# A change to a kernel

A Trainium2 kernel in raw Bass. Each change is traced through the code before it is run; then its result is given, and at the end why.

## The inputs

From the reference program:

~~~python
D_MODEL = 1024
BATCH = 1
SEQ = 512
DEPTH = 2
GRID_W = 64
CTX_LEN = 256
N_MIXERS = 2
GLA_HEADS = 4
GLA_DK = D_MODEL // 2
GLA_DV = D_MODEL
GLA_DK_HEAD = GLA_DK // GLA_HEADS
GLA_DV_HEAD = GLA_DV // GLA_HEADS
GLA_LOW_RANK = 16
GLA_GATE_NORM = 16.0
GLA_CHUNK = 64
ROPE_BASE = 10000.0
NA_HEADS = 16
NA_HEAD_DIM = D_MODEL // NA_HEADS
NA_KH = 8
NA_KW = 16
D_FF = 2816
CONV_W = 3
EPS = 1e-6
BLOCK = 128
MLA_HEADS = 8
MLA_NOPE = 64
MLA_ROPE = 32
MLA_V = 64
MLA_Q_RANK = 384
MLA_KV_RANK = 256
SB_HEADS = 8
SB_DIM = 64
RET_HEADS = 8
RET_DK = 64
RET_DV = 64
BRANCH_WIDTH = 512
N_BRANCH = 3
D_FF_2 = 4 * D_MODEL
IN_SIZES = (MLA_Q_RANK, MLA_KV_RANK, MLA_ROPE,
            SB_HEADS * SB_DIM, SB_HEADS * SB_DIM, SB_HEADS * SB_DIM,
            RET_HEADS * RET_DK, RET_HEADS * RET_DK, RET_HEADS * RET_DV, RET_HEADS * RET_DV,
            N_BRANCH * D_MODEL)
D_IN = sum(IN_SIZES)
_drawn_inputs = setup_inputs
def setup_inputs(seed=0):
    out = dict(first_inputs(seed))
    for name, value in second_inputs(seed + 1).items():
        if name != "x":
            out[name + "_2"] = value
    return out
def setup_inputs(seed=0):
    import zlib
    import numpy as np
    out = dict(_drawn_inputs(seed))
    spreads = {}
    factors = {'norm1_g': 4.853,
     'norm2_g': 4.669,
     'ffn_conv_b': 7.171,
     'gla_a_b': 4.37,
     'gla_norm_g': 8.0,
     'na_rpb': 8.0,
     'norm_mix_g_2': 2.799,
     'mla_q_norm_g_2': 8.0,
     'mla_kv_norm_g_2': 8.0,
     'ret_norm_g_2': 6.805,
     'final_norm_g_2': 8.12,
     'norm_mlp_g_2': 5.118}
    for name, (base, spread) in spreads.items():
        noise = np.random.default_rng([zlib.crc32(name.encode()), seed]).standard_normal(out[name].shape)
        drawn = base * np.exp(spread * noise) if base else spread * noise
        out[name] = __import__('jax').numpy.asarray(drawn.astype(out[name].dtype))
    for name, factor in factors.items():
        out[name] = (out[name] * factor).astype(out[name].dtype)
    return out
~~~

## The kernel

This version passes the check below. Parts that the changes do not touch are left out, as marked.

~~~python
import itertools
import numpy as np
import concourse.bass as bass
from concourse import mybir
ALU = mybir.AluOpType
ACT = mybir.ActivationFunctionType
AX = mybir.AxisListType
F32 = mybir.dt.float32
F32R = mybir.dt.float32r
U8 = mybir.dt.uint8
I32 = mybir.dt.int32
D = 1024
T0, TC, TL = 768, 256, 512
FF = 2816
KB = 1024
CW = 1024
NR, NS, LOOK = 3, 3, 2
IN_OFF = [0, 384, 640, 672, 1184, 1696, 2208, 2720, 3232, 3744, 4256]
NEG = -1.0e30
SEGL, SEGC = (TC, TL), (0, TC)
SEGS = [SEGL, SEGC]
# ... lines 22 to 25 left out
class Line:
    def __init__(self, e, sem, at, real):
        self.e, self.sem, self.at, self.real, self.n, self.met, self.came = e, sem, at, real, 0, {}, {}
    def did(self, *name):
        self.n += 1
        self.at[name] = (self.sem, self.n)
        return self.sem
    def note(self, *name):
        self.at[name] = (self.sem, self.n)
    def lands(self, sem, *name):
        self.came[sem.name] = self.came.get(sem.name, 0) + 16
        self.at[name] = (sem, self.came[sem.name])
        return sem
    def wait_ge(self, *names):
        if not self.real:
            return
        most = {}
        for name in names:
            sem, value = self.at[name]
            if value > most.get(sem.name, (None, self.met.get(sem.name, 0)))[1]:
                most[sem.name] = (sem, value)
        for sem, value in most.values():
            self.e.wait_ge(sem, value)
            self.met[sem.name] = value
class Dry:
    def op(self, *args, **kw):
        return self
    matmul = transpose = activation = preload_act_table_set = tensor_tensor = tensor_scalar = op
    scalar_tensor_tensor = tensor_tensor_reduce = tensor_copy = tensor_reduce = reciprocal = op
# ... lines 55 to 64 stand in the diff
        for g in range(K // 256):
            S(name, idx, g * 256, 2, plain(c0, w), banks)
    def turns(n, width, first=0):
        return itertools.cycle([tuple(range(first + a, first + a + width)) for a in range(0, n, width)])
    V = (0, 1, 2, 3, 4, 5)
# ... lines 70 to 76 stand in the diff
            next(fill, None)
    def ffn(i, width, fill):
        turn = turns(6 if fill else 8, width)
        side = ada(fill)
        for half in range(2):
# ... lines 82 to 88 left out
            if half:
                turn = turns(6, width)
            for ct in range(8):
                b = next(turn)
                S("ffn_w_out", (i,), 1408 * half, 8, plain(128 * ct), b)
                S("ffn_w_out", (i,), 1408 * half + 1024, 3, plain(128 * ct), b)
# ... lines 95 to 102 stand in the diff
        S("gla_w_in", (0,), 0, 8, plain(128 * ct), next(turn))
        if ct:
            beside(side)
    S("gla_a_w1", (0,), 0, 8, [("c", 0, 32), ("z", 0, 96)], next(turn))
    beside(side)
    for cg in range(2):
# ... lines 109 to 111 left out
    turn = turns(4, 2)
    for ct in range(8):
# ... lines 114 to 116 left out
    turn = turns(6, 2)
    next(turn)
    for ct in range(8):
        S("gla_w_out", (0,), 0, 8, plain(128 * ct), next(turn))
    ffn(0, 2, FILL_FFN)
    turn = turns(8, 1)
    for ct in range(8):
        S("na_w_qkv", (0,), 0, 8, plain(128 * ct), next(turn))
    turn = turns(8, 2)
    for ct in range(8, 16):
        S("na_w_qkv", (0,), 0, 8, plain(128 * ct), next(turn))
    for cg in range(2):
        moving("na_w_qkv", (0,), D, 2048 + 512 * cg, 512, ((0, 1, 2, 3, 4, 5), (6, 7, 0, 1, 2, 3))[cg])
    turn = turns(6, 1)
    for ct in range(8):
        S("na_w_out", (0,), 0, 8, plain(128 * ct), next(turn))
    ffn(1, 1, [])
    for l in range(2):
        turn = turns(6, 1)
        for ct in range(5):
# ... lines 137 to 160 left out
        turn = turns(3, 1)
        for ct in range(8):
            if ct == 1:
                turn = turns(6, 1)
# ... lines 165 to 167 left out
        turn = turns(6, 1)
        for ct in range(8):
            S("w_out_2", (l,), 0, 8, plain(128 * ct), next(turn))
        turn = turns(8, 1)
        for half in range(2):
            for j in range(16):
                S("w_up_2", (l,), 0, 8, plain(2048 * half + 128 * j), next(turn))
            if half:
                turn = turns(6, 1)
            for ct in range(8):
# ... lines 178 to 184 stand in the diff
        at = 0
        for name, n in [("c", 8), ("c_ctx", 8), ("ada_b", 96), ("norm1_g", 16), ("norm2_g", 16), ("conv_w", 132),
# ... lines 187 to 193 left out
def shape_constants():
# ... lines 195 to 216 left out
    for n in range(1, 8):
        s_ = 1 << (7 - n)
        same = i // s_ == j // s_
        right = i // s_ % 2 == 1
        lc[:, 0, n] = same & np.where(right, j <= i, j > i)
# ... lines 222 to 229 stand in the diff
        if d % 32 < 16:
            pm[d + 16, d] = -1
# ... lines 232 to 252 left out
class Buf:
    def __init__(self, hi, lo):
# ... lines 255 to 267 stand in the diff
    out_written = nc.alloc_semaphore("out_written")
    BASE = 16512
    def at(name, shape, dt, off):
        return nc.alloc_sbuf_tensor_at(name, shape, dt, offset=BASE + int(off))
    def ring(name, n, off, shape=(128, TL), dt=F32):
        size = 4 * int(np.prod(shape[1:]))
        full = tuple(slice(None) for _ in shape)
        return [at(f"{name}{i}", list(shape), dt, off + size * i)[full] for i in range(n)]
    P0 = 46 * KB
    oC, oA, oX0, oV, oR, oT = (P0 + x * KB for x in (0, 24, 72, 96, 120, 144))
# ... lines 278 to 291 stand in the diff
    WLO = at("wlo", [128, NS, CW], F32R, 34 * KB)
    PS = [nc.alloc_psum_tensor(f"ps{i}", [128, 512], F32)[:, :] for i in range(8)]
    X = at("x", [128, 8, T0], F32, oC)
    XT, CTX = A["x_t"].rearrange("(k p) t -> p k t", p=128), A["ctx_t"].rearrange("(k p) t -> p k t", p=128)
    def col(name, i=0):
        a, _ = sm[name]
        return SMT[:, a + i:a + i + 1]
    def mod(i, part, v, k):
        return MOD[:, i, 8 * part + k, v:v + 1]
# ... lines 301 to 316 stand in the diff
        if (i, cg) < (0, 4):
            return [("modmm", 0, cg - 2)] if cg >= 2 else []
        return [("modmm", i, cg - 1) if cg else ("modmm", 0, 11)]
    NORM = [(ring(f"nrs{b}_", 1, oV + 8 * KB * b), ring(f"ntr{b}_", 3, oV + 2 * KB + 8 * KB * b)) for b in range(2)]
    QK = at("gqk", [128, 4, 2, T0], F32, oX0)
    Qt, Kt = QK[:, :, 0, :], QK[:, :, 1, :]
    Vt = at("gv", [128, 6, D], F32, oV)
    Rt = at("gr", [128, 8, T0], F32, oR)
# ... lines 325 to 334 stand in the diff
    ER = at("ge", [128, 3, 2, T0], F32, oA)
    XK = [at(f"gxk{i}", [128, T0], F32, oA + 18 * KB + 6 * KB * i) for i in range(2)]
    XQ = [at(f"gxq{i}", [128, T0], F32, oA + 21 * KB + 6 * KB * i) for i in range(2)]
    KTs = at("gkt", [128, 2, 6, 128], F32, oA + 30 * KB)
    Qes = [at(f"gqe{i}", [128, 2, T0], F32, o) for i, o in enumerate((oA + 36 * KB, 6 * KB))]
# ... lines 340 to 346 stand in the diff
    GM = at("gmask", [128, 7, 128], U8, 45 * KB)
    EBs = [at(f"geb{i}", [128, 2, 6], F32, 5 * KB + 800 + 64 * i) for i in range(2)]
    YH = at("gyh", [128, 8, T0], F32R, oR)
    YL = at("gyl", [128, 8, T0], F32R, oX0)
# ... lines 351 to 400 left out
    W = oR
# ... lines 402 to 464 left out
    def fence(name):
# ... lines 466 to 472 stand in the diff
            assert plan[i][0] == name, (plan[i], name)
            return i
        def bank(b, *by):
            q.wait_ge(*emptied.get(b, ()))
            emptied[b] = by
            return PS[b]
        def lin(name, V, ready, segs, parts=((8, 0),)):
            ps, job = None, None
            for pi, (kt, x0) in enumerate(parts):
# ... lines 482 to 485 left out
                q.wait_ge(("hi", i))
                for k in range(kt):
                    q.wait_ge(*ready(x0 + k))
                    for ti, (w, xs) in enumerate(((WHI, V.hi), (WHI, V.lo), (WLO, V.hi))):
                        if ti == 2:
                            q.wait_ge(("lo", i))
                        for si, (p, (c0, n)) in enumerate(zip(ps, segs)):
                            if pi == 0 and k == 0 and ti == 0:
                                bank(plan[i][6][si], ("ev", job, si))
                            m = e.matmul(p[:, 0:n], tiles(w, i)[:, k, :], xs[:, x0 + k, c0:c0 + n],
                                         start=pi == 0 and k == 0 and ti == 0, stop=i == job and k == kt - 1 and ti == 2,
                                         skip_group_check=True)
                m.then_inc(q.did("mm", i))
        def lin_part(i, V, ready, segs, k0, k1):
# ... lines 500 to 511 left out
            if k1 == 8:
                m.then_inc(q.did("mm", i))
        def lin_pair(names, V, ready, segs):
            js = [chunk(name) for name in names]
            ps = [[PS[b] for b in plan[i][6]] for i in js]
            for k in range(8):
                for i, p2 in zip(js, ps):
# ... lines 519 to 521 left out
                    q.wait_ge(("hi", i), *ready(k))
                    for ti, (w, xs) in enumerate(((WHI, V.hi), (WHI, V.lo), (WLO, V.hi))):
                        if ti == 2:
                            q.wait_ge(("lo", i))
                        for p, (c0, n) in zip(p2, segs):
                            m = e.matmul(p[:, 0:n], tiles(w, i)[:, k, :], xs[:, k, c0:c0 + n],
                                         start=k == 0 and ti == 0, stop=k == 7 and ti == 2, skip_group_check=True)
                    if k == 7:
                        m.then_inc(q.did("mm", i))
        def lin_tok(name, V, ready, chunks, tts, x0=0, beside=None):
# ... lines 532 to 538 stand in the diff
                    for k in range(2):
                        q.wait_ge(*ready(x0 + 2 * g + k))
                        for pi, (w, xs) in enumerate(((WHI, V.hi), (WHI, V.lo), (WLO, V.hi))):
                            m = e.matmul(p, xs[:, x0 + 2 * g + k, c0:c0 + 128], tiles(w, i)[:, k, :],
                                         start=g == 0 and k == 0 and pi == 0,
                                         stop=g == chunks - 1 and k == 1 and pi == 2, skip_group_check=True)
                m.then_inc(q.did("mm", i))
                if beside:
                    beside()
        def square_sum(S, k, n, p, start, stop, r=0, buf=1):
# ... lines 549 to 551 left out
        def stats_add(S, k, last, ctx=None):
            if last:
                p = bank(*stats_bank[S])
                q.wait_ge(("sqacc", S, last - 1) if last > 1 else ("sq", S, 0, 0), ("fix",))
                e.matmul(p, ONES, SQ[0], start=True, stop=False, skip_group_check=True).then_inc(q.did("sqmm", S, "acc"))
# ... lines 557 to 562 left out
        def with_stats(S, step, ctx=None, last=True):
# ... lines 564 to 567 left out
                    stats_add(S, ct - 1, None, ctx)
# ... lines 569 to 595 stand in the diff
            for g in range(4):
                ada_chunk(i, cg, g)
                yield
            yield
            ada_turn(i, cg, mb_bank)
            yield
        def ada_beside(fill):
            for n, (i, cg) in enumerate(fill):
                for g in range(4):
                    if n and g == 1:
                        ada_turn(*fill[n - 1], 7)
                    ada_chunk(i, cg, g)
                    yield
            ada_turn(*fill[-1], 7)
            yield
        def beside(side, n=1):
            for _ in range(n):
                next(side, None)
        k = 0
        for cg in range(4):
# ... lines 616 to 641 left out
        side = ada_beside(FILL_IN)
# ... lines 643 to 645 left out
        for ct in range(2, 8):
# ... lines 647 to 652 left out
        for cg in range(2):
            lin_tok("gla_w_in", H, hr, 4, TOK6, beside=lambda: beside(side))
        first = decays(0)
        for ct in range(8):
# ... lines 657 to 672 left out
        def rests(h):
            for b in range(3):
                p = bank(7 if b == 1 else b // 2, ("gkte", h, b))
                q.wait_ge(("ghi", h), ("glo", h), ("lc",))
                for o, d, c0, n in (((0, 0, 0, 4),), ((0, 0, 4, 2), (256, 1, 0, 2)), ((0, 1, 2, 4),))[b]:
                    for j, g in enumerate((GH, GL)):
                        m = e.matmul(p[:, o:o + 128 * n], LC[:, d, 8, :], g[h % 2][:, c0:c0 + n, d, :], start=j == 0, stop=j == 1,
                                     skip_group_check=True)
# ... lines 681 to 688 left out
        def diagonal(h):
            for s in range(2):
                p = bank(5 + s, ("gat0", h, s))
                q.wait_ge(("rope", h), ("rope", 4 + h))
                for c in range(3):
                    cc = slice(384 * s + 128 * c, 384 * s + 128 * c + 128)
                    m = e.matmul(p[:, 128 * c:128 * c + 128], Kt[:, h, cc], Qt[:, h, cc], start=True, stop=True,
                                 skip_group_check=True)
                m.then_inc(q.did("gqk", h, s))
        def scores(h, s_):
            l = s_.bit_length() - 1
            for s in range(2):
                p = bank(5 + s, ("gat", h, l, s))
                q.wait_ge(("gxk", h, l), ("gxq", h, l))
                for c in range(3):
                    cc = slice(384 * s + 128 * c, 384 * s + 128 * c + 128)
                    m = e.matmul(p[:, 128 * c:128 * c + 128], XK[l % 2][:, cc], XQ[l % 2][:, cc], start=True, stop=True,
                                 skip_group_check=True)
# ... lines 707 to 715 left out
        def outputs(h):
            for n in range(4):
# ... lines 718 to 720 left out
                for c in range(3):
# ... lines 722 to 728 left out
                    for j, (l_, r_) in enumerate(terms):
                        m = e.matmul(p[:, 128 * c:128 * c + 128], l_, r_, start=j == 0, stop=j == len(terms) - 1,
                                     skip_group_check=True)
# ... lines 732 to 783 left out
        for _ in outputs(3):
# ... lines 785 to 800 left out
        def conv_ffn(i, segs, side, fill):
            q.note(f"end_mix{i}", "pe")
            if i == 0:
                ready = h_ready("f0")
            else:
                ready = lambda k: [("nl", "f1l", k)]
            q.note(f"end_fnorm{i}", "pe")
            YF = Buf(FH[i], FL[i])
            S = f"ffn{i}"
            for half in range(2):
                for j in range(11):
                    if half == 0 and j == 0:
                        lin_pair(["ffn_w_in", "ffn_w_in"], H, ready, segs)
                    else:
                        lin("ffn_w_in", H, ready, segs)
                        if j:
                            beside(fill)
                        lin("ffn_w_in", H, ready, segs)
                    if half or j:
                        beside(fill)
                def y_of(k):
                    return [("fl", i, 11 * half + k, si) for si in range(len(segs))]
                def out_ct(ct):
                    lin("ffn_w_out", YF, y_of, segs, ((8, 0), (3, 8)))
                    if half:
                        next(side, None)
                    else:
                        beside(fill, 2)
                if half:
                    beside(fill)
                    with_stats(S, out_ct, True if i == 0 else None)
                else:
                    for ct in range(8):
                        out_ct(ct)
                    q.note("fhalf", i)
# ... lines 836 to 840 left out
        for ct in range(2, 8):
            lin("na_w_qkv", H, lr, [SEGL])
        hr = h_ready("n")
        for ct in range(8, 16):
            lin("na_w_qkv", H, hr, HALF)
        for cg in range(2):
# ... lines 847 to 899 left out
        for l in range(2):
# ... lines 901 to 1098 left out
            last = last_tiles()
# ... lines 1100 to 1130 left out
    def act_program(q):
        e = q.e
        count = itertools.count()
        made = itertools.count()
        table = [None]
        last = [-1]
        def high_half():
            j = last[0] = next(made)
            q.wait_ge(("raw", j), *([("mm", j - NS)] if j >= NS else []), *([("gom", 3, 1, 1)] if 0 < j - CORE < 3 else []))
            e.activation(flat(WHI, j), raw(j), ACT.Copy).then_inc(q.did("hi", j))
        def chunk(name, held=0, until=N):
            i = next(count)
            assert plan[i][0] == name, (plan[i], name)
            while last[0] < min(i - held + LOOK, until - 1, N - 1):
                high_half()
            return i
# ... lines 1147 to 1152 left out
        def norm_high(N_, stats, si, srcs, hi_of, mem, free, wid=D, bias=None, rbank=6):
# ... lines 1154 to 1156 left out
            q.wait_ge(("sqmm", stats, srcs - 1, si), ("small",), *free)
            e.activation(rs[:, 0:n], PS[rbank][:, 0:n], ACT.Ln, scale=1.0 / wid, bias=col("eps")
                         ).then_inc(q.did("ln", stats, si))
            q.wait_ge(("ln", stats, si))
            e.activation(rs[:, 0:n], rs[:, 0:n], ACT.Exp, scale=-0.5).then_inc(q.did("rs", N_))
            for k in range(srcs):
# ... lines 1163 to 1165 left out
                q.wait_ge(("nt", N_, k), *free)
                if bias is None:
                    e.activation(hi_of(k), t, ACT.Copy).then_inc(q.did("nh", N_, k))
                else:
                    e.activation(hi_of(k), t, ACT.Identity, bias=bias(k)).then_inc(q.did("nh", N_, k))
# ... lines 1171 to 1182 stand in the diff
            e.activation(SQ[buf][:, 0:n], src, ACT.Square).then_inc(q.did("sq", S, k, r))
        sq_by = [[], []]
        def stats_square(S, k, last_, srcs):
            for r, (src, ready) in enumerate(srcs):
# ... lines 1187 to 1192 left out
        def with_stats(S, step, ctx=False, high=None):
            def srcs(ct):
                own = [(lat(X, ct), [("x", S, ct, 0)])]
                return own + [(X[:, ct, 0:TC], [("x", S, ct, 1)])] if ctx else own
            for ct in range(8):
                step(ct)
                if ct:
                    stats_square(S, ct - 1, 7, srcs(ct - 1))
            if high:
                high(7)
            stats_square(S, 7, 7, srcs(7))
# ... lines 1204 to 1236 stand in the diff
            for si, (c0, n) in enumerate(HALF):
                q.wait_ge(("mm", i), *f0)
# ... lines 1239 to 1268 stand in the diff
        def decays(h):
            g = GT[h % 2]
# ... lines 1271 to 1281 left out
            e.activation(GH[h % 2][:, :, :, :].rearrange("p c d k -> p (c d k)"), g, ACT.Copy).then_inc(q.did("ghi", h))
            yield
        new = decays(0)
        for ct in range(8):
            i = chunk("gla_w_in", until=CORE + 1)
            other_table("silu")
            for si, (c0, n) in enumerate(HALF):
# ... lines 1289 to 1295 stand in the diff
        fa = fence("end_in")
        def exps(h, u, d):
# ... lines 1298 to 1300 left out
            for b in range(3):
                free = [("ge_free", *before)] if before else fa
                q.wait_ge(("gsum", h, u, d, b), *free)
# ... lines 1304 to 1323 left out
        def gate(h, s):
            c0, before = 384 * s, (h, s - 1) if s else (h - 1, 1)
            for e_ in range(2):
                free = fa if before[0] < 0 else [("glm", 3, 1, 1)] if (h, s) == (3, 1) else [("ggn", *before, 1), ("gnm", *before)]
# ... lines 1328 to 1341 left out
        for _ in new:
# ... lines 1343 to 1377 left out
        for _ in outputs(3):
# ... lines 1379 to 1386 left out
        def conv_ffn(i, segs, mixer, side, fill):
# ... lines 1388 to 1397 left out
            def gate_in(ia, n):
                for si, (c0, w) in enumerate(segs):
                    o = 1 if c0 == 0 else 259
                    q.wait_ge(("mm", ia), ("pad", i, n) if n < 2 else ("cv", i, n - 2, len(segs) - 1))
                    e.activation(PADS[n % 2][:, o:o + w], PS[plan[ia][6][si]][:, 0:w], ACT.Copy).then_inc(q.did("ev", ia, si))
# ... lines 1403 to 1405 left out
                    e.activation(c, c, ACT.Silu).then_inc(q.did("cs", i, n, si))
# ... lines 1407 to 1411 left out
            for half in range(2):
                for jj in range(11):
                    n = 11 * half + jj
                    if n == 0:
                        ia, iv = [chunk("ffn_w_in", m) for m in range(2)]
                        following = chunk("ffn_w_in")
                        gate_in(ia, n)
# ... lines 1419 to 1442 stand in the diff
            return lat(t, k).rearrange("p (c r) -> p r c", r=8)
# ... lines 1444 to 1448 left out
        def evac_q(i, ct):
            p = PS[plan[i][6][0]]
            q.wait_ge(("mm", i), *f)
            e.activation(NQ[:, ct, :], p, ACT.Copy, scale=0.125).then_inc(q.did("ev", i, 0))
# ... lines 1453 to 1455 left out
        for ct, i in enumerate(pair + [third]):
# ... lines 1457 to 1460 left out
        for ct in range(3, 8):
            evac_q(chunk("na_w_qkv"), ct)
        for ct in range(8):
# ... lines 1464 to 1468 left out
        for cg in range(2):
# ... lines 1470 to 1776 left out
    def dve_program(q):
        e = q.e
        count = itertools.count()
        last = [-1]
        def low_half():
            j = last[0] = last[0] + 1
            q.wait_ge(("hi", j), *([("mm", j - NS)] if j >= NS else []), *([("gom", 3, 1, 1)] if 0 < j - CORE < 3 else []))
            e.tensor_tensor(flat(WLO, j), raw(j), flat(WHI, j).bitcast(F32), ALU.subtract).then_inc(q.did("lo", j))
        def chunk(name, held=0, until=N):
            i = next(count)
            assert plan[i][0] == name, (plan[i], name)
            while last[0] < min(i - held + LOOK, until - 1, N - 1):
                low_half()
            return i
        def norm_low(N_, stats, srcs, x_of, scale, hi_of, lo_of, mem, free, bias=None):
# ... lines 1792 to 1796 left out
            def low(k):
                q.wait_ge(("nh", N_, k))
                if bias is None:
                    e.tensor_tensor(lo_of(k), tile(k), hi_of(k).bitcast(F32), ALU.subtract).then_inc(q.did("nl", N_, k))
                else:
                    e.scalar_tensor_tensor(lo_of(k), tile(k), bias(k), hi_of(k).bitcast(F32), ALU.add, ALU.subtract
                                           ).then_inc(q.did("nl", N_, k))
            for k in range(srcs):
                x, ready = x_of(k)
                q.wait_ge(("rs", N_), *ready, *free, *([("nl", N_, k - 3)] if k >= 3 else []))
                e.scalar_tensor_tensor(tr[k % 3][:, 0:n], x, scale(k), rs[:, 0:n], ALU.mult, ALU.mult
                                       ).then_inc(q.did("nt", N_, k))
                if k:
                    low(k - 1)
# ... lines 1811 to 1848 stand in the diff
                        ada_rows(i, cg, 6)
                    yield
            ada_add(*fill[-1], 7)
            yield
        def beside(side, n=1):
            for _ in range(n):
                next(side, None)
        def scale_cols(i, n):
            g0 = sm[("norm1_g", "norm2_g")[n]][0] + 8 * i
            for v in range(2):
                q.wait_ge(("mod", i, 6 * n + 3))
                e.scalar_tensor_tensor(ACOL[:, i, n, v, :], MOD[:, i, 24 * n + 8:24 * n + 16, v], 1.0, SMT[:, g0:g0 + 8],
                                       ALU.add, ALU.mult).then_inc(q.did("acol", i, n))
        for cg in range(4):
# ... lines 1863 to 1869 stand in the diff
            x = (Qt if ct < 4 else Kt)[:, ct % 4, TC:]
            q.wait_ge(("ropemm", ct), ("cg",), *(f0 if ct < 4 else [("rope", ct - 4)]))
            e.tensor_tensor(GTR[ct % 4], PS[4 + ct % 2], SIN, ALU.mult).then_inc(q.did("rtmp", ct))
            q.wait_ge(("rcos", ct), ("rtmp", ct))
            e.tensor_tensor(x, x, GTR[ct % 4], ALU.add).then_inc(q.did("rope", ct))
        def decays(h):
# ... lines 1876 to 1883 left out
            e.tensor_tensor(GL[h % 2][:, :, :, :].rearrange("p c d k -> p (c d k)"), g,
# ... lines 1885 to 1891 stand in the diff
        rope(0)
        for ct in range(2, 8):
# ... lines 1894 to 1899 left out
        for _ in range(8):
# ... lines 1901 to 1903 left out
        for ct in range(8):
# ... lines 1905 to 1912 left out
        def mixes(h, s_):
            u, l = (7 - (s_.bit_length() - 1)) // 2, s_.bit_length() - 1
            free = [("glm", h, l + 2, 1)] if l < 5 else [("glm", h - 1, 6 - l, 1)] if h else fa
# ... lines 1916 to 1954 left out
        def gate(h, s):
            cs = slice(384 * s, 384 * s + 384)
# ... lines 1957 to 2031 left out
        for ct in range(8):
# ... lines 2033 to 2115 left out
        for _ in range(5 + 16):
# ... lines 2117 to 2146 left out
        for ct in range(8):
# ... lines 2148 to 2188 left out
        for l in range(2):
# ... lines 2190 to 2307 left out
            def ret_rotate(j, n):
                name, dst, b = (("rq", RQ), ("rk", RK))[n] + (n if j else 6 + n,)
                free = f if j < 2 else [("rs", l, j - 2, 2)]
# ... lines 2311 to 2410 left out
            def add_down(S, ct, i, n):
# ... lines 2412 to 2415 left out
                e.tensor_tensor(x, x, t, ALU.add).then_inc(q.did("x", S, ct, 0))
# ... lines 2417 to 2433 left out
    def pool_program(q):
        e = q.e
        def square_sums(S, last_):
# ... lines 2437 to 2443 stand in the diff
            q.wait_ge(("ropemm", ct), ("cg",))
# ... lines 2445 to 2471 left out
        for l in range(2):
# ... lines 2473 to 2488 left out
            for ct in range(8):
                for n in range(1, 3):
                    m = 3 * ct + n
                    q.wait_ge(("gprod", l, m), ("gused", l, m - 1))
                    e.tensor_tensor(ACC[ct % 2], ACC[ct % 2], G[m % 2], ALU.add).then_inc(q.did("gused", l, m))
# ... lines 2494 to 2497 left out
            for half in range(2):
                for jj in range(16):
                    r_ = RL[(16 * half + jj) % 3]
                    q.wait_ge(("relu", l, 16 * half + jj))
                    e.tensor_tensor(r_, r_, r_, ALU.mult).then_inc(q.did("usq", l, 16 * half + jj))
            square_sums(f"mlp{l}", 7)
# ... lines 2504 to 2520 stand in the diff
                if i + 1 >= upto:
                    return
        def first(name):
            return next(i for i, c in enumerate(plan) if c[0] == name)
# ... lines 2525 to 2537 stand in the diff
        weights(first("gla_w_out") + 1)
        load(GM[:, :, :].rearrange("p a b -> p (a b)"), A["gmask"], "gmask", after=fence("end_in"))
# ... lines 2540 to 2543 left out
        q.wait_ge(("gom", 2, 1, 1))
        weights(first("na_w_qkv") + LOOK + 8)
        def bias(j, v, *after):
            q.wait_ge(*after)
            e.dma_start(X[:, bias_slab(v, 0):bias_slab(v, 0) + 2, 0:256],
                        A["nab"][2 * j:2 * j + 2, :, 256 * v:256 * v + 256].rearrange("h p k -> p h k")
                        ).then_inc(q.lands(nab_in[v], "nab", j, v), 16)
# ... lines 2551 to 2604 left out
def pack(inputs):
    f = np.float32
    arr = {}
# ... lines 2608 to 2614 stand in the diff
        W = srcs[name][idx]
        n = 128 * kt * w
        view = flat[at:at + n].reshape(128, kt, w)
        o = 0
        for kind, c0, cw in cols:
            if kind == "z":
                view[:, :, o:o + cw] = 0
            else:
                view[:, :, o:o + cw] = W[k0:k0 + 128 * kt, c0:c0 + cw].reshape(kt, 128, cw).transpose(1, 0, 2)
# ... lines 2624 to 2629 stand in the diff
    def put(name, a):
        s, n = sm[name]
        small[:, s:s + n] = np.asarray(a).reshape(n, 128).T
# ... lines 2633 to 2661 left out
        arr[n] = cons[n]
# ... lines 2663 to 2666 left out
    for v in range(3):
# ... lines 2668 to 2671 left out
        cs = np.clip(c - 8, 0, 48)
# ... lines 2673 to 2688 left out
~~~

## The check

Each version is built for the chip and then run in the instruction-level simulator with its race detector on. The run must end, and the outputs must be finite and agree with the reference within bounds. A version can fail by a data race, a semaphore race, a deadlock, NaN or inf, wrong values, a read of memory that it has not written, or a refusal by the build. The simulator fills memory that was never written with NaN and refuses most reads of bytes that still belong to an earlier tile.

## Change 1, to the kernel above

~~~diff
--- before.py
+++ after.py
@@ -55,10 +55,12 @@
     copy_predicated = memset = dma_start = wait_ge = then_inc = op
 FILL_IN = [(0, cg) for cg in range(4, 10)]
 FILL_FFN = [(0, 10), (0, 11)] + [(1, cg) for cg in range(12)]
+SIDE = [(i, cg, g) for i, cg in [(0, cg) for cg in range(4)] + FILL_IN + FILL_FFN for g in range(4)]
+SIDE_IN, SIDE_FFN = 16, 16 + 4 * len(FILL_IN)
 def plain(c0, w=128):
     return [("c", c0, w)]
 def weight_plan():
-    plan = []
+    plan, side_at = [], []
     def S(name, idx, k0, kt, cols, banks):
         plan.append((name, idx, k0, kt, tuple(cols), sum(w for _, _, w in cols), tuple(banks)))
     def moving(name, idx, K, c0, w, banks):
@@ -70,7 +72,7 @@
     def ada(fill):
         for i, cg in fill:
             for g in range(4):
-                S("ada_w", (i,), 256 * g, 2, plain(512 * cg, 512), (6,))
+                side_at.append(len(plan))
                 yield
     def beside(fill, n=1):
         for _ in range(n):
@@ -95,8 +97,7 @@
                 if not half:
                     beside(side, 2)
         assert next(side, None) is None
-    for cg in range(4):
-        moving("ada_w", (0,), D, 512 * cg, 512, (cg % 2,))
+    side_at += [0] * 16
     turn = turns(4, 2)
     side = ada(FILL_IN)
     for ct in range(8):
@@ -178,7 +179,7 @@
                 b = next(turn)
                 for g in range(2):
                     S("w_down_2", (l,), 2048 * half + 1024 * g, 8, plain(128 * ct), b)
-    return plan
+    return plan, side_at
 SMALL = {}
 def small_layout():
     if not SMALL:
@@ -222,8 +223,9 @@
         lc[:, 1, n] = same & np.where(right, j < i, j >= i)
     out["lc"] = lc.reshape(128, -1)
     out["fix"] = np.concatenate([ident, np.ones((128, 128), f)], axis=1)
-    sel = np.zeros((128, 2), f)
-    sel[0, 0] = sel[2, 0] = sel[1, 1] = sel[3, 1] = 1
+    sel = np.zeros((128, 4), f)
+    for k, half, v in itertools.product(range(2), repeat=3):
+        sel[64 * k + 32 * half + v, 2 * half + v] = 1
     out["sel"] = sel
     pm = np.zeros((128, 128), f)
     for d in range(128):
@@ -255,13 +257,14 @@
         self.hi, self.lo = hi, lo
 def build(nc, A, out):
     sm = small_layout()
-    plan = weight_plan()
+    plan, side_at = weight_plan()
     N = len(plan)
     CORE = next(i for i, c in enumerate(plan) if c[0] == "gla_w_out")
     offs = [0]
     for chunk_ in plan:
         offs.append(offs[-1] + 128 * chunk_[3] * chunk_[5])
     done = {n: nc.alloc_semaphore(n + "_done") for n in ("pe", "act", "dve", "pool", "sp")}
+    aw_in = [nc.alloc_semaphore(f"aw_in{i}") for i in range(6)]
     raw_in = [nc.alloc_semaphore(f"raw_in{i}") for i in range(NR)]
     nab_in = [nc.alloc_semaphore(f"nab_in{i}") for i in range(3)]
     loaded = {}
@@ -278,14 +281,12 @@
     SMT = at("small", [128, 448], F32, 0)
     MOD = at("mod", [128, 2, 48, 2], F32, 2 * KB)
     ACOL = at("acol", [128, 2, 2, 2, 8], F32, 2 * KB + 768)
-    SEL = at("sel", [128, 2], F32, 2 * KB + 1024 + 32)
+    SEL = at("sel", [128, 4], F32, 2 * KB + 1024 + 32)
     TINY = at("tiny", [128, 160], F32, 3 * KB + 256)
     TINYS = [TINY[:, 3 * i:3 * i + 3] for i in range(16)]
     FIX = at("fix", [128, 256], F32, 4 * KB)
     IDENT, ONES = FIX[:, 0:128], FIX[:, 128:256]
-    CS = at("cs", [128, 160], F32R, 5 * KB)
-    CT = at("ct", [128, 2, 8], F32, 5 * KB + 704)
-    CS4 = CS[:, 0:32].rearrange("p (k v) -> p k v", v=4)
+    CS = at("cs", [128, 48], F32, 5 * KB)
     RAW = at("raw", [128, NR, CW], F32, 6 * KB)
     SQ = ring("sq", 2, 18 * KB)
     WHI = at("whi", [128, NS, CW], F32R, 22 * KB)
@@ -301,16 +302,22 @@
     def width(i):
         return plan[i][3] * plan[i][5]
     def raw(i):
-        return RAW[:, i % NR, 0:width(i)]
+        return RAW[:, (i + 1) % NR, 0:width(i)]
     def flat(W, i):
-        return W[:, i % NS, 0:width(i)]
+        return W[:, (i + 1) % NS, 0:width(i)]
     def tiles(W, i):
         return flat(W, i).rearrange("p (k n) -> p k n", k=plan[i][3])
-    ROWS0 = ring("rows", 2, oT)
-    ROWS1 = at("rows2", [128, 512], F32, 18 * KB)[:, :]
+    ROWS0 = ring("rows", 2, oT, (128, 256))
+    ROWS1 = at("rows2", [128, 256], F32, 18 * KB)[:, :]
+    AWS = [[at(f"aw{n}_{s}", [128, 2, 512], F32, o) for s, o in enumerate(os_)]
+           for n, os_ in enumerate((range(oR, oR + 24 * KB, 4 * KB), (oC + 16 * KB, oC + 20 * KB),
+                                    (oT + 12544, oX0 + 66 * KB)))]
     AH = at("ah", [128, 8, T0], F32R, oA)
     AL = at("al", [128, 8, T0], F32R, oA + 24 * KB)
     H = Buf(AH, AL)
+    def side_slot(m):
+        slots = AWS[(m >= SIDE_IN) + (m >= SIDE_FFN)]
+        return slots[m % len(slots)], len(slots)
     def rows_of(i, cg):
         return ROWS0[cg % 2] if (i, cg) < (0, 4) else ROWS1
     def rows_before(i, cg):
@@ -325,10 +332,10 @@
     CG = at("cg", [128, 1280], F32, oT)
     PG, ID2, COS, SIN = (CG[:, a:b] for a, b in ((0, 128), (128, 256), (256, 768), (768, 1280)))
     LC = at("lc", [128, 2, 9, 128], F32R, oT + KB)
-    LCS = at("lcs", [128, 2304], F32, oC + 12 * KB)
+    LCS = at("lcs", [128, 2304], F32, oC + 6 * KB)
     W2 = at("w2", [128, 2, 512], F32, oT + 10 * KB + 256)
     LOW = at("low", [128, T0], F32, oT + 14 * KB + 256)
-    GTR = ring("gtr", 4, oC)
+    GTR = ring("gtr", 3, oC) + ring("gtr_", 1, 20 * KB)
     GH = [at(f"gh{i}", [128, 6, 2, 128], F32R, oC + 12 * KB * i) for i in range(2)]
     GL = [at(f"gl{i}", [128, 6, 2, 128], F32R, oC + 12 * KB * i + 6 * KB) for i in range(2)]
     GT = [at(f"gt{i}", [128, 1536], F32, oC + 12 * KB * i + 6 * KB)[:, :] for i in range(2)]
@@ -340,7 +347,7 @@
     ATT = [at(f"gatt{i}", [128, T0], F32, oA + 42 * KB + 3 * KB * i) for i in range(2)]
     SQO = [[at(f"gsq{n}{i}", [128, 384], F32, o) for i, o in enumerate(os_)]
            for n, os_ in enumerate(((20 * KB, 18 * KB), (oA + 27 * KB, oA + 28 * KB + 512)))]
-    assert CORE % NS == 2
+    assert (CORE + 1) % NS == 2
     STt = [at(f"gst{i}", [128, 5, 256], F32, o) for i, o in enumerate((22 * KB, 34 * KB))]
     KTOK = at("gktok", [128, 6, 128], F32, 27 * KB)
     Os = [[at(f"go{n}{i}", [128, T0], F32, o + 3 * KB * i) for i in range(2)] for n, o in enumerate((39 * KB, oA + 12 * KB))]
@@ -466,7 +473,7 @@
         return [(name, n) for n in ("pe", "act", "dve", "pool")]
     def pe_program(q):
         e = q.e
-        count = itertools.count()
+        count, side_count = itertools.count(), itertools.count()
         emptied = {}
         def chunk(name):
             i = next(count)
@@ -532,7 +539,7 @@
             for g in range(chunks):
                 i = chunk(name)
                 if g == 0:
-                    last = i + (2 if beside else 1) * (chunks - 1)
+                    last = i + chunks - 1
                 q.wait_ge(("hi", i), ("lo", i))
                 for ti, (b, c0) in enumerate(zip(plan[i][6], tts)):
                     p = bank(b, ("ev", last, ti)) if g == 0 else PS[b]
@@ -569,27 +576,25 @@
             if last:
                 stats_add(S, 7, 7, ctx)
         def ada_chunk(i, cg, g):
-            c = chunk("ada_w")
-            b = plan[c][6][0]
+            m = next(side_count)
+            b = cg % 2 if m < SIDE_IN else 6
             if g == 0:
                 bank(b, ("rows", i, cg))
             p = PS[b]
-            q.wait_ge(("hi", c), ("cs", 1), ("cs", 3))
+            q.wait_ge(("aw", m), ("cs",))
             for k in range(2):
-                cs = CS[:, 4 * (2 * g + k):4 * (2 * g + k) + 128]
-                for pi, w in enumerate((WHI, WLO)):
-                    if pi:
-                        q.wait_ge(("lo", c))
-                    m = e.matmul(p, cs, tiles(w, c)[:, k, :], start=g == 0 and k == 0 and pi == 0,
-                                 stop=g == 3 and k == 1 and pi == 1, skip_group_check=True)
-            m.then_inc(q.did("mm", c))
+                for half in range(2):
+                    at32, at2 = 64 * k + 32 * half, 2 * (2 * g + k)
+                    mm = e.matmul(p[at32:at32 + 32, 0:256], CS[:, at2:at2 + 32], side_slot(m)[0][:, k, 256 * half:256 * half + 256],
+                                  start=g == 0, stop=g == 3, skip_group_check=True)
+            mm.then_inc(q.did("amm", m))
             if g == 3:
                 q.note("adamm", i, cg)
         def ada_turn(i, cg, mb_bank):
             mb, row = bank(mb_bank, ("mod", i, cg)), rows_of(i, cg)
             q.wait_ge(("rows", i, cg), ("sel",))
-            for j in range(4):
-                m = e.matmul(mb[:, 2 * j:2 * j + 2], row[:, 128 * j:128 * j + 128], SEL[:, :], start=True, stop=True,
+            for j in range(2):
+                m = e.matmul(mb[:, 4 * j:4 * j + 4], row[:, 128 * j:128 * j + 128], SEL[:, :], start=True, stop=True,
                              skip_group_check=True)
             m.then_inc(q.did("modmm", i, cg))
         def ada(i, cg, mb_bank):
@@ -1171,12 +1176,13 @@
                 if k:
                     yield
             yield
-        def norm_two(N_, stats, i, n, mem, free):
+        def norm_two(N_, stats, i, n, mem, free, between=()):
             gens = [norm_high(N_ + v, stats, r, 8, lambda k, a=a, w=w: AH[:, k, a:a + w], mem[r],
                               free + [("acol", i, n)], bias=lambda k, r=r: mod(i, 3 * n, r, k), rbank=6 + r)
                     for r, (v, (a, w)) in enumerate((("l", SEGL), ("c", SEGC)))]
-            for _ in zip(*gens):
-                pass
+            for k, _ in enumerate(zip(*gens)):
+                if k in between:
+                    high_half()
         def square(S, k, r, src, buf, *ready):
             q.wait_ge(*ready)
             n = src.shape[-1]
@@ -1204,33 +1210,18 @@
         ca = sm["c"][0]
         other_table("silu")
         q.wait_ge(("small",))
-        e.activation(CT[:, :, :].rearrange("p a b -> p (a b)"), SMT[:, ca:ca + 16], ACT.Silu).then_inc(q.did("ct"))
-        for v in range(2):
-            q.wait_ge(("ct",), ("cs_zero",))
-            e.activation(CS4[:, :, v], CT[:, v, :], ACT.Copy).then_inc(q.did("cs", v))
-        def ada(i, cg):
-            for g in range(4):
-                chunk("ada_w")
-                yield
-            yield
-            yield
-        def ada_beside(fill, until=N):
-            for _ in fill:
-                for g in range(4):
-                    chunk("ada_w", until=until)
-                    yield
-        def beside(side, n=1):
-            for _ in range(n):
-                next(side, None)
+        q.wait_ge(("cs_zero",))
+        e.activation(CS[:, 0:16].rearrange("p (k v) -> p v k", v=2), SMT[:, ca:ca + 16].rearrange("p (v k) -> p v k", v=2),
+                     ACT.Silu).then_inc(q.did("cs"))
         k = 0
         for cg in range(4):
-            for n, _ in enumerate(ada(0, cg)):
+            for n in range(6):
                 if (cg, n) in STATS0_AT:
                     square("x", k, 0, lat(X, k), 0, *sq_by[0], ("x_lat", k // 4))
                     square("x", k, 1, X[:, k, 0:TC], 1, *sq_by[1], ("x_ctx",))
                     sq_by[:] = [[("sqmm", "x", k, 0)], [("sqmm", "x", k, 1)]]
                     k += 1
-        norm_two("g", "x", 0, 0, NORM, [])
+        norm_two("g", "x", 0, 0, NORM, [], (0, 1))
         q.note("end_norm0", "act")
         f0 = fence("end_norm0")
         def evac_qk(i, ct):
@@ -1239,30 +1230,23 @@
                 e.activation((Qt if ct < 4 else Kt)[:, ct % 4, c0:c0 + n], PS[plan[i][6][si]][:, 0:n], ACT.Copy,
                              scale=128.0 ** -0.5 if ct < 4 else 1.0).then_inc(q.did("ev", i, si))
             q.note("qk", ct)
-        side = ada_beside(FILL_IN, until=CORE + 1)
         pair = [chunk("gla_w_in", n) for n in range(2)]
         for ct, i in enumerate(pair):
             evac_qk(i, ct)
-        beside(side)
         for ct in range(2, 8):
             evac_qk(chunk("gla_w_in"), ct)
-            beside(side)
         i = chunk("gla_a_w1")
         for si, (c0, n) in enumerate(HALF):
             q.wait_ge(("mm", i), *f0)
             e.activation(LOW[:, c0:c0 + n], PS[plan[i][6][si]][:, 0:n], ACT.Copy).then_inc(q.did("ev", i, si))
             q.note("low", si)
-        beside(side)
         for cg in range(2):
             for g in range(4):
                 i = chunk("gla_w_in")
-                if g < 3:
-                    beside(side)
             for ti, b in enumerate(plan[i][6]):
                 q.wait_ge(("mm", i), *f0)
                 e.activation(Vt[:, ti, 512 * cg:512 * cg + 512], PS[b], ACT.Copy).then_inc(q.did("ev", i, ti))
                 q.note("v", ti, cg)
-            beside(side)
             if cg == 0:
                 q.wait_ge(("lc_raw",), ("rope", 7), ("rcos", 7))
                 e.activation(LC[:, :, :, :].rearrange("p d n t -> p (d n t)"), LCS[:, :], ACT.Copy).then_inc(q.did("lc"))
@@ -1289,7 +1273,6 @@
                 q.wait_ge(("mm", i), *f0)
                 e.activation(Rt[:, ct, c0:c0 + n], PS[plan[i][6][si]][:, 0:n], ACT.Silu).then_inc(q.did("ev", i, si))
                 q.note("r", ct, si)
-            beside(side)
             if ct in (1, 2, 5, 6):
                 next(new)
         q.note("end_in", "act")
@@ -1419,24 +1402,18 @@
                         value_in(iv, n)
                     else:
                         gate_in(following if n == 1 else chunk("ffn_w_in"), n)
-                        if jj:
-                            beside(fill)
                         value_in(chunk("ffn_w_in"), n)
-                    if n:
-                        beside(fill)
                 def out_ct(ct):
                     chunk("ffn_w_out")
                     chunk("ffn_w_out")
                     if half:
                         next(side, None)
-                    else:
-                        beside(fill, 2)
                 if half:
                     with_stats(f"ffn{i}", out_ct, i == 0)
                 else:
                     for ct in range(8):
                         out_ct(ct)
-        conv_ffn(0, SEGS, "gla", iter(()), ada_beside(FILL_FFN))
+        conv_ffn(0, SEGS, "gla", iter(()), iter(()))
         q.note("end_ffn0", "act")
         f = fence("end_ffn0")
         def by_column(t, k):
@@ -1811,38 +1788,35 @@
                     yield
             low(srcs - 1)
             yield
-        def norm_two(N_, i, n, mem, free, ready):
+        def norm_two(N_, i, n, mem, free, ready, between=()):
             gens = [norm_low(N_ + v, None, 8, lambda k, a=a, w=w, r=r: (X[:, k, a:a + w], ready(k, r)),
                              lambda k, r=r: ACOL[:, i, n, r, k:k + 1],
                              lambda k, a=a, w=w: AH[:, k, a:a + w], lambda k, a=a, w=w: AL[:, k, a:a + w],
                              mem[r], free + [("acol", i, n)], bias=lambda k, r=r: mod(i, 3 * n, r, k))
                     for r, (v, (a, w)) in enumerate((("l", SEGL), ("c", SEGC)))]
-            for _ in zip(*gens):
-                pass
-        for v in range(2):
-            q.wait_ge(("cs", v))
-            e.tensor_tensor(CS4[:, :, 2 + v], CT[:, v, :], CS4[:, :, v].bitcast(F32), ALU.subtract
-                            ).then_inc(q.did("cs", 2 + v))
+            for k, _ in enumerate(zip(*gens)):
+                if k in between:
+                    low_half()
         def ada_rows(i, cg, b):
             q.wait_ge(("adamm", i, cg), *rows_before(i, cg))
-            e.tensor_copy(rows_of(i, cg), PS[b]).then_inc(q.did("rows", i, cg))
+            e.tensor_copy(rows_of(i, cg), PS[b][:, 0:256]).then_inc(q.did("rows", i, cg))
         def ada_add(i, cg, b):
             ab = sm["ada_b"][0] + 48 * i + 4 * cg
             q.wait_ge(("modmm", i, cg), ("small",))
-            e.tensor_tensor(MOD[:, i, 4 * cg:4 * cg + 4, :], PS[b][:, 0:8].rearrange("p (j v) -> p j v", v=2),
-                            SMT[:, ab:ab + 4].unsqueeze(2).to_broadcast([128, 4, 2]), ALU.add).then_inc(q.did("mod", i, cg))
+            e.tensor_tensor(MOD[:, i, 4 * cg:4 * cg + 4, :].rearrange("p (h j) v -> p h j v", h=2),
+                            PS[b][:, 0:8].rearrange("p (j h v) -> p h j v", h=2, v=2),
+                            SMT[:, ab:ab + 4].rearrange("p (h j) -> p h j", h=2).unsqueeze(3).to_broadcast([128, 2, 2, 2]),
+                            ALU.add).then_inc(q.did("mod", i, cg))
         def ada(i, cg, mb_bank):
             for g in range(4):
-                chunk("ada_w")
                 yield
             ada_rows(i, cg, cg % 2)
             yield
             ada_add(i, cg, mb_bank)
             yield
-        def ada_beside(fill, until=N):
+        def ada_beside(fill):
             for n, (i, cg) in enumerate(fill):
                 for g in range(4):
-                    chunk("ada_w", until=until)
                     if n and g == 2:
                         ada_add(*fill[n - 1], 7)
                     if g == 3:
@@ -1863,7 +1837,7 @@
             for _ in ada(0, cg, 2 + cg % 2):
                 pass
         scale_cols(0, 0)
-        norm_two("g", 0, 0, NORM, [], lambda k, r: [("x_ctx",)] if r else [("x_lat", k // 4)])
+        norm_two("g", 0, 0, NORM, [], lambda k, r: [("x_ctx",)] if r else [("x_lat", k // 4)], (0, 1))
         q.note("end_norm0", "dve")
         f0 = fence("end_norm0")
         def rope(ct):
@@ -1885,7 +1859,7 @@
                             GH[h % 2][:, :, :, :].rearrange("p c d k -> p (c d k)").bitcast(F32), ALU.subtract
                             ).then_inc(q.did("glo", h))
             yield
-        side = ada_beside(FILL_IN, until=CORE)
+        side = ada_beside(FILL_IN)
         for n in range(2):
             chunk("gla_w_in", n)
         beside(side)
@@ -2437,7 +2411,7 @@
             for k in range(1, last_):
                 q.wait_ge(("sq", S, k, 0), ("sq", S, 0, 0), *([("sqacc", S, k - 1)] if k > 1 else []))
                 e.tensor_tensor(SQ[0], SQ[0], SQ[1], ALU.add).then_inc(q.did("sqacc", S, k))
-        e.memset(CS[:, :].bitcast(F32), 0.0).then_inc(q.did("cs_zero"))
+        e.memset(CS[:, :], 0.0).then_inc(q.did("cs_zero"))
         q.note("end_norm0", "pool")
         for ct in range(8):
             x = (Qt if ct < 4 else Kt)[:, ct % 4, TC:]
@@ -2504,17 +2478,36 @@
         q.note("end_mlp2", "pool")
     def sp_program(q):
         e = q.e
-        count = itertools.count()
+        count, side_count = itertools.count(), itertools.count()
         def load(dst, src, *name, after=()):
             if name not in loaded:
                 loaded[name] = nc.alloc_semaphore("in_" + "_".join(map(str, name)))
             q.wait_ge(*after)
             e.dma_start(dst, src).then_inc(q.lands(loaded[name], *name), 16)
+        def side():
+            m = next(side_count)
+            slot, n = side_slot(m)
+            first_in = {SIDE_IN: fence("end_norm0"), SIDE_FFN: [("gom", 2, 1, 1)], SIDE_FFN + 1: [("mm", CORE + 7)]}
+            q.wait_ge(*([("amm", m - n)] if m not in (*range(6), SIDE_IN, SIDE_IN + 1, SIDE_FFN, SIDE_FFN + 1) else []),
+                      *first_in.get(m, []))
+            e.dma_start(slot[:, :, :], A["ada"][131072 * m:131072 * m + 131072].rearrange("(p k n) -> p k n", p=128, k=2)
+                        ).then_inc(q.lands(aw_in[m % n], "aw", m), 16)
+        def side_turn(m):
+            if m in (SIDE_IN, SIDE_IN + 1):
+                return LOOK + 1
+            if m in (SIDE_FFN, SIDE_FFN + 1):
+                return CORE + (5, 13)[m - SIDE_FFN]
+            return min(side_at[m - 2] + 5, CORE) if m < SIDE_FFN else side_at[m - 2] + 5
+        turns = iter([(side_turn(m), m) for m in range(SIDE_IN, len(SIDE))] + [(N + 1, None)])
+        turn = [next(turns)]
         def weights(upto):
             while True:
                 i = next(count)
                 if i >= N:
                     return
+                while turn[0][0] <= i:
+                    side()
+                    turn[0] = next(turns)
                 q.wait_ge(*([("lo", i - NR)] if i >= NR else []))
                 e.dma_start(raw(i), A["weights"][offs[i]:offs[i + 1]].rearrange("(p w) -> p w", w=width(i))
                             ).then_inc(q.lands(raw_in[i % NR], "raw", i), 16)
@@ -2525,13 +2518,18 @@
         load(SMT[:, 0:sm["_n"]], A["small"], "small")
         load(FIX[:, :], A["fix"], "fix")
         load(SEL[:, :], A["sel"], "sel")
-        weights(4)
+        for _ in range(4):
+            side()
         load(lat4(X, 0), XT[:, 0:4, :], "x_lat", 0)
-        weights(6)
+        for _ in range(2):
+            side()
         load(X[:, :, 0:TC], CTX, "x_ctx")
-        weights(8)
+        for _ in range(2):
+            side()
         load(lat4(X, 4), XT[:, 4:8, :], "x_lat", 1)
-        weights(16 + LOOK + 1)
+        for _ in range(8, 16):
+            side()
+        weights(LOOK + 1)
         load(CG[:, :], A["cg"], "cg", after=[("modmm", 0, 2), ("modmm", 0, 3)])
         load(W2[:, :, :].rearrange("p a b -> p (a b)"), A["a_w2"], "w2")
         load(LCS[:, :], A["lc"], "lc_raw", after=fence("end_norm0"))
@@ -2608,7 +2606,7 @@
     srcs = {n: np.asarray(inputs[n]) for n in inputs}
     a1 = srcs["gla_a_w1"]
     srcs["gla_a_w1"] = np.concatenate([a1[:, 0], a1[:, 1]], axis=2)
-    plan = weight_plan()
+    plan, _ = weight_plan()
     flat = np.empty(sum(128 * c[3] * c[5] for c in plan), f)
     at = 0
     for name, idx, k0, kt, cols, w, _ in plan:
@@ -2624,6 +2622,8 @@
             o += cw
         at += n
     arr["weights"] = flat
+    ada = srcs["ada_w"].reshape(2, 4, 2, 128, 12, 512).transpose(0, 4, 1, 3, 2, 5)
+    arr["ada"] = np.ascontiguousarray(np.stack([ada[c] for c in SIDE])).reshape(-1)
     sm = small_layout()
     small = np.zeros((128, sm["_n"]), f)
     cons = shape_constants()
~~~

### Trace

1. The hunks in diff order.
- Plan: `ada_w` chunks leave the weight plan. `side_at` records positions; `SIDE` has 16 + 24 + 56 = 96 entries.
- `sel` becomes [128, 4].
- Build: six `aw_in` semaphores. `CS` becomes F32 [128, 48] and `CT` goes. Raw/hi/lo slots shift to `(i + 1) % 3`.
- Memory: `ROWS` shrink to 256 columns, three `AWS` slot groups appear, `LCS` moves to oC+6 KB, `GTR[3]` moves to 20 KB.
- PE: `lin_tok` gets a new `last`; `ada_chunk` writes four 32-partition blocks of bank `cg % 2` or 6; `ada_turn` uses two matmuls.
- ACT and DVE: chunk calls for ada go. `norm_two` interleaves two halves. `ada_add` gets a new layout.
- Pool: memset of `CS`.
- SP: `side()` DMAs are issued by turn.
- Pack: `arr["ada"]`.

2. Is the plan arithmetic right? Before CORE stand 8 q/k, 1 `gla_a_w1`, 2·4 v and 8 r chunks, so CORE = 25. `(CORE + 1) % NS` = 26 % 3 = 2, so the assert holds. The old count was 16 + 25 + 24 = 65, also 2 mod 3. CORE, CORE+1 and CORE+2 therefore fall on physical slots 2, 0, 1 as before, which keeps the `("gom", 3, 1, 1)` guards on slots 0 and 1 right. `raw_in[i % NR]` need not equal the slot number, because both have period 3 and the wait is on `lo(i - 3)`.

3. Does the data match? `ada_w` is reshaped to (i, g, k, p, cg, n) and transposed to (i, cg, g, p, k, n). Each item has 128·2·512 = 131072 elements, the DMA's stride. Row 256g+128k+p meets `CS` column 2(2g+k)+v, written by Silu through `p (k v) -> p v k`. The last slice is 14..45, inside 48. Columns 16..47 are zeroed by Pool, and ACT waits `("cs_zero",)` before writing; PE waits `("cs",)`. Nothing is read unwritten.

4. Do the four `start=g == 0` matmuls clear each other? Outputs start at partitions 0, 32, 64, 96 (64k+32half), one quadrant each. The Trainium skill's PSUM page says `first_mm` clears the bank only on the quadrants written, so each quadrant keeps its own group over g = 0..3. All share row tile 0 with K = 128, so they are different column tiles, which may share a bank. Operands are both plain F32 and 256 columns fit. The 32-column stationary fills the quadrant, so all 128 partitions of the 256 columns are written before `tensor_copy`. The suspicion closes.

5. Does the regrouping fit? `ada_turn` gives mb[p, 4j+2half+v] = sum over k of row[64k+32half+v, 128j+p]. Other rows are finite and meet zeros in SEL. The second `start=True` clears bits, not data. `ada_add` reads `(j h v)` as h, j, v and writes block 4cg+2h+j, which is column 256h+128j. The bias index matches. Three free dimensions per operand match the 3-D patterns the skill gives for `s3s3d3_tt`, and only one input is in PSUM.

6. Phase 1, m = 0..15, six 4 KB slots at oR (24 KB exactly). m = 0..5 wait for nothing; m = 6 waits `amm` 0, m = 15 waits `amm` 9. Each `aw_in` has one DMA in flight, since `amm(m-6)` follows PE's wait on `aw(m-6)`. x_lat 0 and x_ctx precede sides 6 and 7, and `amm` 0 needs only cs and `aw` 0. x_lat 1 waits only on `amm` 1 through SP order. Rt is written after f0. No cycle.

7. Phase 2, slots oC+16 and oC+20 KB. m = 16 waits `fence("end_norm0")`; m = 17 follows on the same queue. X readers and the users of aw_in0 (m = 12) and aw_in1 (m = 13) are behind that fence. LCS covers oC+6..15 KB, GTR[0..2] 0..6 KB, so none overlap. GTR[3] at 20..22 KB is SQ[1], dead behind f0; ROWS1 is 18..19 KB.

8. Does LCS collide with GT[0] (oC+6..12 KB)? ACT reads LCS in the `cg == 0` trip, before `new = decays(0)` advances at ct = 1. The first writer of GT[0] stands in lines left out; nothing printed shows it early. PE's bank reuse for later chunks waits ACT evacuations that follow the LC copy. GT[1]/GH[1] overlap the slots, and their first writers are also left out; the fence `end_in` and PE order after `amm` 39 are the likely guards.

9. Do SP turns deadlock? Side m≥18 goes before weight `side_at[m-2] + 5`, so SP must have issued weight side_at[m-2]+4, which waits `lo(side_at[m-2] + 1)`. DVE emits that by chunk side_at[m-2] through LOOK = 2; it needs `mm` two before side_at[m-2]. First: side_at[16] = 2, side 18 before weight 7, needing lo(3); PE needs side 18 only after chunk 3. Middle: side 32 is needed after chunk 17 (side_at 18); turn side_at[30]+5 = 16+5 = 21 needs lo(17), which chunk 17 needs anyway. Last: sides 38 and 39 are capped at CORE = 25; weight 24 needs lo(21), and PE needs them after chunks 23 and 24. No cycle.

10. Phase 3. m = 40 goes before weight CORE+5; weight CORE+4 waited lo(CORE+1), itself behind `gom` (3,1,1), so W2 and LOW under oT+12.25 KB are dead. m = 41 waits `("mm", CORE + 7)`, after the last YH read, at oR+18..22 KB. PE needs 40 after chunk CORE+10 and 41 after CORE+11; SP reaches 41 after weight CORE+12, which needs lo(CORE+9). In the output loop two sides sit at index t with side_at[m-2] at most t-2, needing at most lo(t-1). Closed. FFN buffer addresses are left out.

11. Norm interleaving: before DVE's `low_half` 0, both generators have issued their nt 0 and nt 1, which ACT needs before `high_half` 0. raw 0..2 are issued without awaiting the norm. No cycle; zip needs no code after the last yield.

12. `last = i + chunks - 1`: v chunks are now consecutive, and ACT names `ev` by the fourth chunk, so the names meet. ACT's `for n in range(6)` equals the old six yields. Removed `cs` and `ct` waits go with their producers in the printed lines.

13. Nothing printed fails. The riskiest new access is the side DMA into oT+12.25 KB and oR+18 KB in phase 3; `first_in` with `gom` (2,1,1) and `mm` CORE+7 orders it against the mixer, while the FFN buffers there are unseen. The forecast is a pass, with the remaining doubt on those overlaps and on GT[0] against LCS.

Verdict before the run: it passes the check (chance of passing: 80 in 100).

### Result

The version passed the check. It also gave the right result on a Trainium2 chip.

## Why change 1 passed

A near version deadlocked:

~~~text
DeadlockException: Deadlock detected!
simulate(): machine quiescent with 33 timeline(s) still parked — deadlock:
  core 0 I-11197: parked on SemWait { wait: SyncWait { sync_type: semaphore, id: 101, ant_name: Some("act_done"), wait_mode: sem_ge_imm, wait_value: Some(337), wait_reg: None }, receive_overhead_ns: 35 }
  core 0 I-12964: parked on SemWait { wait: SyncWait { sync_type: semaphore, id: 106, ant_name: Some("aw_in1"), wait_mode: sem_ge_imm, wait_value: Some(224), wait_reg: None }, receive_overhead_ns: 29 }
[cut]
~~~

From that version to this one:

~~~diff
--- before.py
+++ after.py
@@ -2498,5 +2498,5 @@
             if m in (SIDE_FFN, SIDE_FFN + 1):
                 return CORE + (5, 13)[m - SIDE_FFN]
-            return side_at[m - 2] + 5
+            return min(side_at[m - 2] + 5, CORE) if m < SIDE_FFN else side_at[m - 2] + 5
         turns = iter([(side_turn(m), m) for m in range(SIDE_IN, len(SIDE))] + [(N + 1, None)])
         turn = [next(turns)]
~~~

The tightest place is the end of SP's first long weights call. `weights(first("gla_w_out") + 1)` returns after weight 25 = `CORE`. SP then issues the `GM` load, with `after=fence("end_in")`. Any `FILL_IN` side whose turn is above 25 must wait behind that fence, yet PE runs those sides before the input phase ends.

With one side per chunk from chunk 1 (some of those plan lines are left out), `side_at[35]` is 21, so side 37's uncapped turn is 26; sides 38 and 39 get 27 and 28. `min(side_at[m - 2] + 5, CORE)` puts all three before weight 25.

The near version differs only in that `min`. Its message has a wait for `aw_in1` at 224 = 14 × 16. Sides 1, 7 and 13 give three landings and 17, 19, …, 37 give eleven, so this is `("aw", 37)` in PE. The other wait, `act_done` at 337, stays unidentified: the message does not name the instruction, and `fence("end_in")` lists `pe` first, so SP would be expected to park on `pe_done`. ACT cannot reach `end_in` because PE, short of side 37, does not finish the remaining gate chunks.

The rule comes from the code: SP issues in order, so a DMA needed to finish a phase must precede SP's wait for that phase. The message agrees with it.

The trace in hindsight. The forecast was right. Step 9 decided it but closed the deadlock question only partly: it tested `lo` waits and never the `GM` load's `fence("end_in")`, the wait that makes the cap necessary. Its list is also incomplete: "sides 38 and 39 are capped" is true, but side 37 is capped too, from 26 to 25. Step 13 accordingly named the phase 3 slots as riskiest and missed this place. Steps 8, 10 and 13 left `GT[0]`, `GT[1]`/`GH[1]` and the FFN buffers resting on left-out lines or a guess. The race detector's pass settles those overlaps for the simulator, and the chip run gave the right result. The side positions in step 9 also rest partly on left-out plan lines; the value 224 fits them.

To carry over. When DMAs are placed by turn inside an in-order queue's weight stream, compare each turn with the index at which that stream call returns, and check whether a fence issued next on the queue waits for work that needs a DMA still unissued.
